# A change to a kernel

A Trainium2 kernel in Tile. Each change is traced through the code before it is run; then its result is given, and at the end why.

## The inputs

From the reference program:

~~~python
D_MODEL = 2048
BATCH = 1
SEQ = 256
DEPTH = 1
CHUNK = 64
GLA_HEADS = 4
GLA_DK = D_MODEL // 2 // GLA_HEADS
GLA_DV = D_MODEL // GLA_HEADS
GLA_RANK = 16
GLA_TAU = 16.0
GMLP_BLOCK = 128
GMLP_GROUPS = 4
GMLP_DG = D_MODEL // GMLP_GROUPS
D_FF = ((8 * D_MODEL + 3 * 256 - 1) // (3 * 256)) * 256
PLE_DIM = 256
ALPHA = (2 * DEPTH) ** 0.25
BETA = (8 * DEPTH) ** -0.25
LN_EPS = 1e-5
SPLIT_SIZES = (
    GLA_HEADS * GLA_DK,
    GLA_HEADS * GLA_DK,
    GLA_HEADS * GLA_DV,
    GLA_HEADS * GLA_DV,
    GLA_HEADS * GLA_RANK,
    D_MODEL,
    D_MODEL,
    D_MODEL,
    D_MODEL,
)
D_IN = sum(SPLIT_SIZES)
kernel_name = "hybrid_gla_gmlp_deepnorm_block"
_first_inputs = setup_inputs
_narrow_inputs = setup_inputs
~~~

The reference program's inputs, by name, type and shape:

~~~text
x: float32 [1, 256, 2048]
p: float32 [1, 1, 256, 256]
ln0_g: float32 [2048]
ln0_b: float32 [2048]
w_in: float32 [1, 2048, 14400]
b_in: float32 [1, 14400]
w_f2: float32 [1, 4, 16, 256]
b_f2: float32 [1, 4, 256]
gla_norm_g: float32 [1, 4, 512]
gmlp_ln_g: float32 [1, 4, 512]
gmlp_ln_b: float32 [1, 4, 512]
w_s: float32 [1, 4, 128, 128]
b_s: float32 [1, 4, 128]
w_o: float32 [1, 2048, 2048]
ln1_g: float32 [1, 2048]
ln1_b: float32 [1, 2048]
w_gu: float32 [1, 2048, 11264]
w_down: float32 [1, 5632, 2048]
w_pg: float32 [1, 2048, 2048]
b_pg: float32 [1, 2048]
w_pu: float32 [1, 256, 2048]
ln2_g: float32 [1, 2048]
ln2_b: float32 [1, 2048]
~~~

## The kernel

This version passes the check below. Parts that the changes do not touch are left out, as marked.

~~~python
from collections import deque
from contextlib import ExitStack
import concourse.bass as bass
import concourse.tile as tile
from concourse import mybir
from concourse.masks import make_identity
from concourse._compat import with_exitstack
F32 = mybir.dt.float32
F32R = mybir.dt.float32r
AF = mybir.ActivationFunctionType
ALU = mybir.AluOpType
P = 128
D = 2048
S = 256
NT = S // P
KT = D // P
CH = 64
NCH = S // CH
H = 4
DK = 256
DV = 512
R = 16
DFF = 5632
CB = 512
XC = 1024
KC = 2
S_V, S_IN, S_U0, S_GA, S_WO, S_PG, S_FF, S_DN = 2, 2, 0, 2, 2, 0, 3, 1
SOON = 150
NSLOT = 22
NT2 = 7
ET = mybir.EngineType
ALPHA = 2.0 ** 0.25
EPS = 1e-5
TAU = 16.0
C_Q, C_K, C_V, C_OG, C_FG, C_U, C_Z, C_GA, C_GB = (
    0, 1024, 2048, 4096, 6144, 6208, 8256, 10304, 12352)
@with_exitstack
def block_kernel(ctx: ExitStack, tc: tile.TileContext, x, p, ln0_g, ln0_b, w_in, b_in, w_f2, b_f2,
                 gla_norm_g, gmlp_ln_g, gmlp_ln_b, w_s, b_s, w_o, ln1_g, ln1_b, w_gu, w_down,
                 w_pg, b_pg, w_pu, ln2_g, ln2_b, out):
    nc = tc.nc
    ctx.enter_context(tc.manual_schedule(engines={ET.SP, ET.Pool}))
    x, out = x[0], out[0]
    p, w_in, b_in, w_f2, b_f2 = p[0, 0], w_in[0], b_in[0], w_f2[0], b_f2[0]
    gla_g = gla_norm_g[0].rearrange("h v -> (h v)")
    gm_g = gmlp_ln_g[0].rearrange("h v -> (h v)")
# ... lines 47 to 50 left out
    const = ctx.enter_context(tc.tile_pool(name="const", bufs=1))
    big = ctx.enter_context(tc.tile_pool(name="big", bufs=NSLOT))
    tmp = ctx.enter_context(tc.tile_pool(name="tmp", bufs=4))
    sm = ctx.enter_context(tc.tile_pool(name="sm", bufs=4))
    pacc = ctx.enter_context(tc.tile_pool(name="pacc", bufs=5, space=bass.MemoryType.PSUM))
    paux = ctx.enter_context(tc.tile_pool(name="paux", bufs=3, space=bass.MemoryType.PSUM))
    def slot(name, dt=F32):
        return big.tile([P, 2048], dt, tag="big", name=name)
    def t2(name):
        return tmp.tile([P, CB], F32, tag="t2", name=name, bufs=NT2)
    def tr(name):
        return tmp.tile([P, CB], F32R, tag="t2", name=name, bufs=NT2)
    def aux(name):
        return paux.tile([P, 512], F32, tag="aux", name=name)
    def acc(name):
        return pacc.tile([P, CB], F32, tag="acc", name=name)
    class Feat:
        def __init__(self, name, per=8, lo_apart=True):
            self.name, self.per, self.tiles = name, per, {}
        def _tile(self, i):
            if i not in self.tiles:
                if self.per == 8:
                    self.tiles[i] = (slot(f"{self.name}h{i}", F32R), slot(f"{self.name}l{i}", F32R))
                else:
                    b = slot(f"{self.name}{i}", F32R)
                    self.tiles[i] = (b[:, :1024], b[:, 1024:])
            return self.tiles[i]
        def at(self, k, a=0, b=S, n=1):
            o = (k % self.per) * S
            return tuple(x[:, o + a:o + b] for x in self._tile(k // self.per))
        def group(self, k, n):
            o = (k % self.per) * S
            return tuple(x[:, o:o + n * S].rearrange("p (k s) -> p k s", s=S)
                         for x in self._tile(k // self.per))
    rows_t = {}
    def rowvec(key, src, c0, b):
        k = key, b // 2
        if k not in rows_t:
            rows_t[k] = tmp.tile([P, 2 * CB], F32, tag="bc", name=f"{key}{b // 2}", bufs=2)
            o = c0 + b // 2 * 2 * CB
            nc.sync.dma_start(rows_t[k], src[o:o + 2 * CB].partition_broadcast(P))
        return rows_t[k][:, b % 2 * CB:(b % 2 + 1) * CB]
    def row2(name, srcs, i, b):
        k = name, b // 2
        if k not in rows_t:
            rows_t[k] = slot(f"{name}r{b // 2}")
            for j, src in enumerate(srcs):
                o = b // 2 * 1024
                nc.sync.dma_start(rows_t[k][:, j * 1024:(j + 1) * 1024],
                                  src[o:o + 1024].partition_broadcast(P))
        return rows_t[k][:, i * 1024 + b % 2 * CB:i * 1024 + (b % 2 + 1) * CB]
# ... lines 102 to 106 left out
    ident = const.tile([P, P], F32, name="ident")
    make_identity(nc, ident)
    mhalf = const.tile([P, 4], F32, name="mhalf")
    nc.vector.memset(mhalf, -0.5)
    warm = const.tile([P, 4], F32, name="warm")
    nc.scalar.activation(warm, mhalf, AF.Copy)
    ROW = {}
    cols = {}
    def load_rows(name, parts):
        rows = const.tile([P, P], F32, name=f"{name}_rows")
        nc.gpsimd.memset(rows, 0.0)
        cols[name] = const.tile([P, P], F32, name=f"{name}_cols")
        r0 = 0
        for key, src in parts:
            n = src.shape[0] // P
            eng = nc.scalar if name == "rows1" else nc.sync
            eng.dma_start(rows[r0:r0 + n, :], src.rearrange("(t q) -> t q", q=P))
            ROW[key] = (name, r0)
            r0 += n
        return rows
    ROWS1 = [("ln0g", ln0_g), ("ln0b", ln0_b)]
    ROWS2 = [("bqk", b_in[0:2048]), ("bf2", b_f2.rearrange("h d -> (h d)")), ("ln1g", ln1_g),
             ("ln1b", ln1_b), ("bs", b_s.rearrange("g i -> (g i)")), ("bfg", b_in[C_FG:C_FG + P])]
    rows1 = load_rows("rows1", ROWS1)
    def col(key, i, n=P):
        name, r0 = ROW[key]
        return cols[name][:n, r0 + i:r0 + i + 1]
    steps = []
    halves = []
    G = {}
    jobs = deque()
    state = {"load": 0, "split": 0, "use": 0, "raw": 0, "hl": 0}
    limit = {"raw": 3, "hl": 4}
    pair_open = {}
    pending = []
    def flush():
        while pending:
            pending.pop()()
    def run_jobs(n):
        with tc.high_priority(offset=SOON):
            while n > 0 and jobs:
                jobs.popleft()()
                n -= 1
    class Raw:
        def __init__(self):
            self.tile, self.left, self.name = None, 0, f"raw{len(halves)}"
    def add_half(raw, q, src, nk, ncol):
        halves.append((raw, q, src, nk, ncol))
        return len(halves)
    def add_step(split, use, need, free_raw=(), free_hl=None, hl=1):
        steps.append({"split": split, "use": use, "need": need, "free_raw": free_raw, "hl": hl,
                      "free_hl": 0, "out": None})
        i = len(steps) - 1
        if hl and free_hl is None:
            steps[i]["free_hl"] += 1
        return i
    def add_chunk(src, nk, ncol, consume, free_hl=None):
        if pair_open:
            raw, q = pair_open.pop("x"), 1
        else:
            raw, q = Raw(), 0
            pair_open["x"] = raw
        need = add_half(raw, q, src, nk, ncol)
        n = nk * ncol
        def split():
            return cut(raw.tile[:, q * 1024:q * 1024 + n], f"w{need}", n)
        return add_step(split, lambda w: consume(w[:, :n], w[:, 1024:1024 + n]), need,
                        (raw,) if q else (), free_hl)
    def cut(src, name, n=1024):
        w = slot(f"{name}_s", F32R)
        hi, lo = w[:, :n], w[:, 1024:1024 + n]
        if len(src.shape) == 3:
            hi, lo = (x.rearrange("p (a c) -> p a c", a=src.shape[1]) for x in (hi, lo))
        nc.scalar.activation(hi, src, AF.Copy)
        nc.vector.tensor_tensor(out=lo, in0=src, in1=hi.bitcast(F32), op=ALU.subtract)
        return w
    def load_one():
        raw, q, src, nk, ncol = halves[state["load"]]
        if raw.tile is None:
            raw.tile = slot(raw.name)
            state["raw"] += 1
        nc.sync.dma_start(raw.tile[:, q * 1024:q * 1024 + nk * ncol].rearrange(
            "p (k c) -> p k c", k=nk), src)
        state["load"] += 1
    def load_ready():
        return state["load"] < len(halves) and (
            halves[state["load"]][0].tile is not None or state["raw"] < limit["raw"])
    def split_one():
        st = steps[state["split"]]
        while state["load"] < st["need"]:
            load_one()
        st["out"] = st["split"]()
        state["hl"] += st["hl"]
        state["raw"] -= len(st["free_raw"])
        state["split"] += 1
    def split_ready():
        return state["split"] < len(steps) and (
            state["hl"] + steps[state["split"]]["hl"] <= limit["hl"])
    def ahead(nload, nsplit):
        while state["load"] < min(nload, len(halves)):
            load_one()
        while state["split"] < min(nsplit, len(steps)):
            split_one()
    pre = {}
    def before(c, fn):
        pre.setdefault(c, []).append(fn)
    def later(n, fn):
        before(state["use"] + n, fn)
    def consume(c):
        assert c == state["use"] and c < state["split"], (c, state)
        st = steps[c]
        st["use"](st["out"])
        state["hl"] -= st["free_hl"]
        state["use"] = c + 1
    def pump(upto=None):
        end = len(steps) if upto is None else upto
        while state["use"] < end:
# ... lines 224 to 237 left out
            run_jobs(2 if len(jobs) > 2 else 1)
    def wcols(w, c0, n=CB):
        return w[:, c0:c0 + n].rearrange("(kt p) c -> p kt c", p=P)
    def mm3(ps, xh, xl, wh, wl, start, stop, **kw):
        nc.tensor.matmul(ps, lhsT=xh, rhs=wh, start=start, stop=False, **kw)
        nc.tensor.matmul(ps, lhsT=xl, rhs=wh, start=False, stop=False, **kw)
        nc.tensor.matmul(ps, lhsT=xh, rhs=wl, start=False, stop=stop, **kw)
    def token_block(src, nk, xT, evac, name, held=None, halves=False):
        flush()
        st = {"w": {}}
        nchunk = (nk + KC - 1) // KC
        h0_, h1_ = held or (0, 0)
        def one(i, n, t, c0=0, c1=CB, ps=None):
            hi, lo = st["w"][i]
            ps = st["ps"][t] if ps is None else ps
            x = xT() if callable(xT) else xT
            for k in range(n):
                kk = i * KC + k
                xh, xl = x.at(kk, t * P, (t + 1) * P)
                mm3(ps[:, c0:c1], xh, xl, hi[:, k * CB + c0:k * CB + c1],
                    lo[:, k * CB + c0:k * CB + c1], kk == 0, kk == nk - 1)
        def size(i):
            return min(KC, nk - i * KC)
        def mk(i):
            def consume(hi, lo):
                if i == 0:
                    st["ps"] = [acc(f"{name}_{t}") for t in range(NT)]
                st["w"][i] = (hi, lo)
                keep = h0_ <= i < h1_
                final = i == nchunk - 1
                one(i, size(i), 0)
                if final:
                    if keep:
                        evac(0, st["ps"][0])
                    else:
                        jobs.append(lambda: evac(0, st["ps"][0]))
                if not keep:
                    one(i, size(i), 1)
                elif i == h1_ - 1 and halves:
                    for j in range(2):
                        ps = st["ps"][1] if j == 0 else acc(f"{name}_1b")
                        for ii in range(h0_, h1_):
                            one(ii, size(ii), 1, j * 256, (j + 1) * 256, ps)
                        evac(1, ps, half=j)
                elif i == h1_ - 1:
                    for ii in range(h0_, h1_):
                        one(ii, size(ii), 1)
                if final and not halves:
                    jobs.append(lambda: evac(1, st["ps"][1]))
            return consume
        for i in range(nchunk):
            keep = h0_ <= i < h1_
            n = add_chunk(src[:, i * KC:i * KC + size(i), :], size(i), CB, mk(i),
                          keep if keep else None)
            if keep and i == h1_ - 1:
                steps[n]["free_hl"] += h1_ - h0_
    def sums(xT, s, name):
        full = slot(f"{name}_full")
        per = xT.per
        for k in range(0, 2 * s, per):
            n = min(per, 2 * s - k)
            h, l = xT.group(k, n)
            nc.vector.tensor_tensor(out=full[:, k * S:(k + n) * S].rearrange("p (k s) -> p k s", s=S),
                                    in0=h.bitcast(F32), in1=l.bitcast(F32), op=ALU.add)
        v = full[:, :2 * s * S].rearrange("p (k o t m) -> p k o t m", o=2, t=2, m=P)
        a11, a12, a21, a22 = v[:, :, 0, 0], v[:, :, 1, 0], v[:, :, 0, 1], v[:, :, 1, 1]
        n = 4 * s * P
        f = slot(f"{name}_f")
        q = f[:, :n].rearrange("p (i k m) -> p i k m", i=4, m=P)
        nc.vector.scalar_tensor_tensor(out=q[:, 0], in0=a21, scalar=-1.0, in1=a22, op0=ALU.mult,
                                       op1=ALU.subtract)
        nc.vector.scalar_tensor_tensor(out=q[:, 1], in0=q[:, 0], scalar=-1.0, in1=a11, op0=ALU.mult,
                                       op1=ALU.subtract)
        nc.vector.tensor_tensor(out=q[:, 2], in0=a11, in1=a21, op=ALU.subtract)
        nc.vector.tensor_tensor(out=q[:, 3], in0=a12, in1=q[:, 1], op=ALU.subtract)
        if 2 * n <= 2048:
            w = slot(f"{name}_s", F32R)
            hi, lo = w[:, :n], w[:, 1024:1024 + n]
        else:
            hi, lo = slot(f"{name}_sh", F32R)[:, :n], slot(f"{name}_sl", F32R)[:, :n]
        nc.scalar.activation(hi, f[:, :n], AF.Copy)
        nc.vector.tensor_tensor(out=lo, in0=f[:, :n], in1=hi.bitcast(F32), op=ALU.subtract)
        return tuple(x.rearrange("p (i k m) -> p i k m", i=4, m=P) for x in (hi, lo))
    def pair_block(srcs, nk, xT, evacs, name, s, sT):
        npair = nk // 2
        st, B, wb = {}, {}, {}
        left = {"C11": npair, "C21": npair, "C12": npair, "C22": npair - s}
        raws = [Raw() for i in range(s)]
        need_of = {}
        def x_of():
            return xT() if callable(xT) else xT
        def mul(key, x, w):
            first = key not in B
            if first:
                B[key] = acc(f"{name}_{key}")
            ps = B[key]
            for j, ((xh, xl), (wh, wl)) in enumerate(zip(x, w)):
                for n, (a, b) in enumerate(((xh, wh), (xl, wh), (xh, wl))):
                    nc.tensor.matmul(ps, lhsT=a, rhs=b, start=first and j == 0 and n == 0,
                                     stop=n == 2, skip_group_check=True)
        def seed(key):
            B[key] = acc(f"{name}_{key}")
            with tc.high_priority(offset=SOON):
                nc.scalar.activation(B[key], B["C12"], AF.Copy)
        def keep(key, nm):
            st[nm] = t2(f"{name}_{nm}")
            with tc.high_priority(offset=SOON):
                nc.scalar.activation(st[nm], B[key], AF.Copy)
        def X(i, o, t):
            return x_of().at(2 * i + o, t * P, (t + 1) * P)
        def SX(q, i):
            h, l = sT()
            return h[:, q, i, :], l[:, q, i, :]
        def W(w, q=0):
            return w[:, q * CB:(q + 1) * CB], w[:, 1024 + q * CB:1024 + (q + 1) * CB]
        def done(key):
            left[key] -= 1
            if left[key] == 0:
                t, c = int(key[1]) - 1, int(key[2]) - 1
                jobs.append(lambda: evacs[c](t, B[key], st.get({"C21": "v", "C22": "p7"}.get(key))))
        def q(i, j, n=1):
            return raws[i].tile[:, j * CB:(j + n) * CB]
# ... lines 360 to 362 left out
            def split():
                w = cut(q(i, 0), f"{name}_a{i}", CB)
                r = raws[i].tile.rearrange("p (q c) -> p q c", c=CB)
                nc.vector.tensor_tensor(out=r[:, 0:4:2, :], in0=r[:, 0:4:3, :],
                                        in1=r[:, 2, :].unsqueeze(1).broadcast_to([P, 2, CB]),
                                        op=ALU.subtract)
                return w
            def use(w):
                mul("C12", [X(i, 0, 0)], [W(w)])
                if i == s - 1:
                    seed("C11")
            add_step(split, use, need_of[i])
        def sb(i):
            def p2(j):
                mul("C11", [X(j, 1, 0)], [W(wb[j], 0)])
                done("C11")
            def use(w):
                wb[i] = w
                mul("C21", [SX(2, i)], [W(w, 1)])
                if i:
                    p2(i - 1)
                if i == s - 1:
                    keep("C21", "p7")
                    p2(i)
            n = add_step(lambda: cut(q(i, 1, 2), f"{name}_b{i}"), use, need_of[i], (),
                         None if i == s - 1 else True)
            if i:
                steps[n]["free_hl"] += 1
        def sc(i):
            def split():
                nc.vector.tensor_tensor(out=q(i, 2), in0=q(i, 0), in1=q(i, 3), op=ALU.add)
                w = cut(q(i, 2), f"{name}_c{i}", CB)
                nc.vector.tensor_tensor(out=q(i, 1), in0=q(i, 1), in1=q(i, 2), op=ALU.subtract)
                return w
            def use(w):
                mul("C12", [SX(1, i)], [W(w)])
                if i == s - 1:
                    keep("C12", "v")
            add_step(split, use, need_of[i])
        def sd(i):
            def use(w):
                mul("C12", [SX(0, i)], [W(w, 0)])
                if i == s - 1:
                    seed("C22")
                mul("C21", [X(i, 1, 1)], [W(w, 1)])
                done("C21")
            add_step(lambda: cut(q(i, 0, 2), f"{name}_d{i}"), use, need_of[i])
        def se(i):
            def use(w):
                mul("C12", [SX(3, i)], [W(w)])
                done("C12")
            add_step(lambda: cut(q(i, 3), f"{name}_e{i}", CB), use, need_of[i], (raws[i],))
        def std(i, c):
            def consume(hi, lo):
                w = [(hi[:, o * CB:(o + 1) * CB], lo[:, o * CB:(o + 1) * CB]) for o in range(2)]
                for t in range(NT):
                    mul(f"C{t + 1}{c + 1}", [X(i, 0, t), X(i, 1, t)], w)
                    done(f"C{t + 1}{c + 1}")
            add_chunk(srcs[c][:, 2 * i:2 * i + 2, :], 2, CB, consume)
        c0 = [(lambda i=i: std(i, 0)) for i in range(s, npair)]
        c1 = [(lambda i=i: std(i, 1)) for i in range(s, npair)]
        if s:
            todo = [lambda i=i: sa(i) for i in range(s)] + [flush]
            todo += [lambda i=i: sb(i) for i in range(s)]
            todo.append(c0.pop(0))
            todo += [lambda i=i: sc(i) for i in range(s)]
            todo.append(c0.pop(0))
            todo += [lambda i=i: sd(i) for i in range(s)]
            for i in range(s):
                if c0:
                    todo.append(c0.pop(0))
                todo.append(lambda i=i: se(i))
                if len(c1) > 2 or not c0:
                    todo.append(c1.pop(0))
            todo += c0 + c1
        else:
            todo = [flush] + [f for x in zip(c0, c1) for f in x]
        for f in todo[:-1]:
            f()
        pending.append(todo[-1])
    def soon(n, fn):
        before(len(steps) + n, fn)
    def pairs(w, c0, xT, evac, name, s, sT, bs=(0, 2), vecs=()):
        for b in bs:
            for key, src, o in vecs:
                soon(8, lambda key=key, src=src, o=o, b=b: rowvec(key, src, o, b))
            pair_block((wcols(w, c0 + b * CB), wcols(w, c0 + (b + 1) * CB)), KT, xT,
                       (evac(b), evac(b + 1)), f"{name}{b}", s, sT)
    def rstd_of(var, n, name, eps_scale=None):
        v = sm.tile([P, 4], F32, tag="rs", name=f"{name}_v", bufs=6)
        if eps_scale is None:
            nc.vector.tensor_scalar(out=v[:, :n], in0=var, scalar1=EPS, scalar2=None, op0=ALU.add)
        else:
            nc.vector.tensor_scalar(out=v[:, :n], in0=var, scalar1=eps_scale, scalar2=EPS,
                                    op0=ALU.mult, op1=ALU.add)
        r = sm.tile([P, 4], F32, tag="rs", name=f"{name}_r", bufs=6)
        nc.gpsimd.tensor_tensor(out=r[:, :n], in0=v[:, :n], in1=mhalf[:, :n], op=ALU.pow)
        return r
    def ln_stats_part(stats, j, src):
        nc.vector.bn_stats(out=stats[:, j, :], in_=src)
    def ln_finish(stats, n, name):
        mv = sm.tile([P, 2], F32, tag="mv", name=f"{name}_mv", bufs=6)
        nc.vector.bn_aggr(out=mv, in_=stats[:, :n, :])
        return mv, rstd_of(mv[:, 1:2], 1, name)
    def stats_tile(name):
        return sm.tile([P, 4, 6], F32, tag="st", name=name, bufs=6)
    def transpose4(src, name):
        ps = aux(name)
        for i in range(4):
            nc.tensor.transpose(ps[:, i * P:(i + 1) * P], src[:, i * P:(i + 1) * P], ident)
        return ps
    def split_to(src, xT, k0, t, eng=nc.vector):
        oh, ol = (x[:, :, t * P:(t + 1) * P] for x in xT.group(k0, 4))
        pv = src.rearrange("p (k s) -> p k s", s=P)
        nc.scalar.activation(oh, pv, AF.Copy)
        eng.tensor_tensor(out=ol, in0=pv, in1=oh.bitcast(F32), op=ALU.subtract)
    def affine(eng, out, in_, key, k):
        if eng is nc.scalar:
            nc.scalar.activation(out, in_, AF.Identity, bias=col(key + "b", k), scale=col(key + "g", k))
        else:
            eng.tensor_scalar(out=out, in0=in_, scalar1=col(key + "g", k),
                              scalar2=col(key + "b", k), op0=ALU.mult, op1=ALU.add)
    def turn_gain(ps, key, c, name, eng):
        a = t2(name)
        for i in range(4):
            sl = slice(i * P, (i + 1) * P)
            affine(eng, a[:, sl], ps[:, sl], key, c * 4 + i)
        return a
    def ln_turn(src, xT, t, c, key, name):
        ps = transpose4(src[t][:, c * CB:(c + 1) * CB], f"{name}_ps{t}_{c}")
        a = turn_gain(ps, key, c, f"{name}_{t}_{c}", nc.scalar if c == 3 else nc.vector)
        split_to(a, xT, c * 4, t)
    def pair_ps(src, k0, name):
        ps = aux(f"{name}_ps{k0}")
        for i in range(2):
            for t in range(NT):
                nc.tensor.transpose(ps[:, i * S + t * P:i * S + (t + 1) * P],
                                    src[t][:, (k0 + i) * P:(k0 + i + 1) * P], ident)
        return ps
    def pair_gain(ps, k0, key, name, eng):
        a = t2(f"{name}_{k0}")
        for i in range(2):
            sl = slice(i * S, (i + 1) * S)
            affine(eng, a[:, sl], ps[:, sl], key, k0 + i)
        return a
    def pair_split(a, xT, k0):
        xh, xl = xT.at(k0, 0, 2 * S)
        nc.scalar.activation(xh, a, AF.Copy)
        nc.vector.tensor_tensor(out=xl, in0=a, in1=xh.bitcast(F32), op=ALU.subtract)
    def ln_norm(src, dst, st, name):
        mv, r = ln_finish(st, 4, name)
        nc.vector.tensor_scalar(out=dst, in0=src, scalar1=mv[:, 0:1], scalar2=r[:, 0:1],
                                op0=ALU.subtract, op1=ALU.mult)
    def residual(g, b, c, name):
        gt, bt = (row2(name, (g, b), i, c) for i in range(2))
        for t in range(NT):
            y = h0[t][:, c * CB:(c + 1) * CB]
            nc.gpsimd.tensor_tensor(out=y, in0=y, in1=gt, op=ALU.mult)
            nc.gpsimd.tensor_tensor(out=y, in0=y, in1=bt, op=ALU.add)
    h0 = xs
    h0T = Feat("h0T")
    st0 = [stats_tile(f"st0_{t}") for t in range(NT)]
    def turn_rows(name, rows):
        ps = aux(f"{name}_ps")
        nc.tensor.transpose(ps[:, :P], rows, ident)
        nc.scalar.activation(cols[name], ps[:, :P], AF.Copy)
    def keep_busy(n, name):
        ps = aux(name)
        for i in range(n):
            nc.tensor.transpose(ps[:, :P], ident, ident)
    wsT = tuple(const.tile([P, 512], F32R, name=f"wsT{i}") for i in range(2))
    def wf_job():
        wf = G["wf"] = slot("wf")[:64, :H * DK]
        nc.gpsimd.memset(wf, 0.0)
        for h in range(H):
            nc.sync.dma_start(wf[h * R:(h + 1) * R, h * DK:(h + 1) * DK], w_f2[h])
    def ws_job():
        ws = t2("ws")
        nc.sync.dma_start(ws.rearrange("p (g j) -> p g j", g=4), w_s.rearrange("g i j -> i g j"))
        ps = aux("wsT_ps")
        for g in range(4):
            nc.tensor.transpose(ps[:, g * P:(g + 1) * P], ws[:, g * P:(g + 1) * P], ident)
        wt = t2("wsT")
        nc.scalar.activation(wt, ps, AF.Copy)
        nc.vector.memset(wt.rearrange("p (g i) -> p g i", g=4)[CH:P, :, 0:CH], 0.0)
        nc.scalar.activation(wsT[0], wt, AF.Copy)
        nc.vector.tensor_tensor(out=wsT[1], in0=wt, in1=wsT[0].bitcast(F32), op=ALU.subtract)
    def s0():
        return G["s0"]
    def v_evac(b):
        def evac(t, ps, add=None):
            if "v" not in G:
                G["v"] = [[slot(f"v{i}_{tt}", F32R) for tt in range(NT)] for i in range(2)]
            a = t2(f"av{b}_{t}")
            if add is not None:
                nc.vector.tensor_tensor(out=a, in0=ps, in1=add, op=ALU.add)
                ps = a
            nc.vector.tensor_tensor(out=a, in0=ps, in1=rowvec("bv", b_in, C_V, b), op=ALU.add)
            vh, vl = (x[t][:, b * CB:(b + 1) * CB] for x in G["v"])
            nc.scalar.activation(vh, a, AF.Copy)
            nc.vector.tensor_tensor(out=vl, in0=a, in1=vh.bitcast(F32), op=ALU.subtract)
        return evac
    for b in range(2):
        token_block(wcols(w_in, C_V + b * CB), KT, h0T, v_evac(b), f"v{b}", held=(0, 2) if b == 0 else None)
    if S_V:
        before(len(steps) - 4, lambda: G.update(s0=sums(h0T, S_V, "sv")))
        before(len(steps), lambda: limit.update(raw=4, hl=5))
        pairs(w_in, C_V, h0T, v_evac, "v", S_V, s0, (2,), [("bv", b_in, C_V)])
        flush()
        before(len(steps), lambda: limit.update(raw=3, hl=4))
    else:
        for b in range(2, 4):
            token_block(wcols(w_in, C_V + b * CB), KT, h0T, v_evac(b), f"v{b}")
    for c in range(4):
        before(30 + 5 * c, lambda c=c: residual(ln0_g, ln0_b, c, "ln0"))
    before(10, lambda: G.update(rows2=load_rows("rows2", ROWS2)))
    before(14, lambda: turn_rows("rows2", G["rows2"]))
    before(14, wf_job)
    before(26, ws_job)
    def start():
        mv, r, nb = [None] * NT, [None] * NT, [None] * NT
        def stats(t, c0, c1):
            for c in range(c0, c1):
                ln_stats_part(st0[t], c, xs[t][:, c * CB:(c + 1) * CB])
        def norm_dve(t):
            nb[t] = sm.tile([P, 1], F32, tag="nb", name=f"ln0_nb{t}")
            nc.vector.scalar_tensor_tensor(out=nb[t], in0=mv[t][:, 0:1], scalar=-1.0,
                                           in1=r[t][:, 0:1], op0=ALU.mult, op1=ALU.mult)
            nc.vector.tensor_scalar(out=h0[t][:, :1024], in0=h0[t][:, :1024], scalar1=mv[t][:, 0:1],
                                    scalar2=r[t][:, 0:1], op0=ALU.subtract, op1=ALU.mult)
        def norm_act(t):
            for c in (2, 3):
                sl = slice(c * CB, (c + 1) * CB)
                nc.scalar.activation(h0[t][:, sl], h0[t][:, sl], AF.Identity, bias=nb[t],
                                     scale=r[t][:, 0:1])
        def quad(t, c=0):
            return transpose4(h0[t][:, c * CB:(c + 1) * CB], f"h0t_ps{t}_{c}")
# ... lines 600 to 615 left out
        mv[1], r[1] = ln_finish(st0[1], 4, "ln0_1")
        a0 = turn_gain(q0, "ln0", 0, "h0t_0", nc.vector)
        norm_dve(1)
        ahead(4, 1)
        split_to(a0, h0T, 0, 0, nc.gpsimd)
        q1 = quad(1)
        ps = pair_ps(h0, 4, "h0t")
        a1 = turn_gain(q1, "ln0", 0, "h0t_1", nc.vector)
        ahead(4, 2)
        a = pair_gain(ps, 4, "ln0", "h0t", nc.scalar)
        split_to(a1, h0T, 0, 1, nc.gpsimd)
        pair_split(a, h0T, 4)
        consume(0)
        for c in range(1, 8):
# ... lines 630 to 635 left out
            if k0 < KT:
                a = pair_gain(ps, k0, "ln0", "h0t", nc.vector if c % 2 else nc.scalar)
                ahead(c + 4, c + 2)
                pair_split(a, h0T, k0)
            else:
                ahead(c + 4, c + 3)
    with tc.manual_schedule():
        start()
    fgT = const.tile([64, S], F32, name="fgT")
    def fg_consume(i):
        def consume(hi, lo):
            if i == 0:
                G["fg_ps"] = aux("fg_ps")
            ps = G["fg_ps"][:, :S]
            for k in range(8):
                kk = i * 8 + k
                mm3(ps, hi[:, k * P:(k + 1) * P], lo[:, k * P:(k + 1) * P],
                    *h0T.at(kk), kk == 0, kk == KT - 1)
            if i == 1:
                nc.scalar.activation(fgT, ps[:64], AF.Identity, bias=col("bfg", 0, 64))
                decay_steps()
        return consume
    for i in range(2):
        add_chunk(wcols(w_in, C_FG, P)[:, i * 8:(i + 1) * 8, :], 8, P, fg_consume(i))
    def decay_logits():
        G["qk"] = [slot("qT"), slot("kT")]
# ... lines 662 to 677 left out
    def decay_log(i):
        lg = G["dec"][1]
        sl = slice((i % 2) * 1024, (i % 2 + 1) * 1024)
        if i < 2:
            nc.scalar.activation(lg[:, sl], lg[:, sl], AF.Exp, scale=-1.0)
        else:
            nc.scalar.activation(lg[:, sl], lg[:, sl], AF.Ln, bias=1.0)
    def decay_scan(tl):
        mn, lg = G["dec"]
        for n in range(NCH):
            a = slice(tl * S + n * CH, tl * S + (n + 1) * CH)
            nc.vector.tensor_tensor_scan(out=mn[:, a], data0=mn[:, a], data1=lg[:, a],
                                         initial=0.0, op0=ALU.add, op1=ALU.subtract)
    def decay_ends():
        cum = G["dec"][0].rearrange("p (t n c) -> p t n c", n=NCH, c=CH)
        be = const.tile([P, 8, NCH], F32, name="be")
        nc.vector.tensor_copy(be, cum[:, :, :, CH - 1])
        es = const.tile([P, 8, NCH, NCH], F32, name="es")
# ... lines 696 to 703 left out
    def decay_exp(i):
        (mn, lg), be = G["dec"], G["be"]
        n = 4 * NCH
        sl = slice(i * 1024, (i + 1) * 1024)
        bev = be.rearrange("p t n -> p (t n)")[:, i * n:(i + 1) * n].unsqueeze(2).broadcast_to([P, n, CH])
        m = mn[:, sl].rearrange("p (g c) -> p g c", c=CH)
        nc.vector.tensor_tensor(out=m, in0=bev, in1=m, op=ALU.subtract)
        later(3, lambda: nc.scalar.activation(lg[:, sl], mn[:, sl], AF.Exp, scale=1.0 / TAU))
    def decay_steps():
        later(2, decay_logits)
        for i, n in enumerate((4, 5, 7, 8)):
            later(n, lambda i=i: decay_log(i))
        for i in range(8):
            later(9 + i, lambda i=i: decay_scan(i))
        later(17, decay_ends)
        for i in range(2):
            later(18 + 2 * i, lambda i=i: decay_exp(i))
    def feat_block(c0, evac, name):
        st = {}
        src = wcols(w_in, c0)
        def mk(i):
            def consume(hi, lo):
                if i == 0:
                    st["ps"] = [pacc.tile([P, CB], F32, tag="acc", name=f"{name}_{t}")
                                for t in range(2)]
                for k in range(KC):
                    kk = i * KC + k
                    for f in range(4):
                        o = k * CB + f * P
                        ps = st["ps"][f // 2][:, (f % 2) * S:(f % 2 + 1) * S]
                        mm3(ps, hi[:, o:o + P], lo[:, o:o + P], *h0T.at(kk),
                            kk == 0 and f % 2 == 0, kk == KT - 1, skip_group_check=True)
                if i == KT // KC - 1:
# ... lines 737 to 741 left out
    def q_evac(b):
        def evac(f, ps):
            for j in range(2):
                tl = b * 4 + f * 2 + j
                nc.scalar.activation(G["qk"][0][:, tl * S:(tl + 1) * S], ps[:, j * S:(j + 1) * S],
                                     AF.Identity, bias=col("bqk", tl))
        return evac
    def k_evac(b):
        def evac(f, ps):
            for j in range(2):
                tl = b * 4 + f * 2 + j
                nc.vector.scalar_tensor_tensor(
                    out=G["qk"][1][:, tl * S:(tl + 1) * S], in0=ps[:, j * S:(j + 1) * S],
                    scalar=col("bqk", 8 + tl),
                    in1=G["dec"][1][:, tl * S:(tl + 1) * S], op0=ALU.add, op1=ALU.mult)
            if b == 1 and f == 1:
                for h in range(H):
                    jobs.append(lambda h=h: gla_query(h))
                    jobs.append(lambda h=h: gla_scores(h))
                    jobs.append(lambda h=h: gla_out(h))
# ... lines 762 to 794 left out
        def q(tl, n):
            return G["qk"][0][:, (2 * h + tl) * S + n * CH:(2 * h + tl) * S + (n + 1) * CH]
        def k(tl, m):
            return G["qk"][1][:, (2 * h + tl) * S + m * CH:(2 * h + tl) * S + (m + 1) * CH]
# ... lines 799 to 812 left out
    def gla_out(h):
# ... lines 814 to 818 left out
        ss = sm.tile([P, 4], F32, tag="ss", name=f"ss{h}")
# ... lines 820 to 829 left out
        for t in range(NT):
            nc.vector.scalar_tensor_tensor(out=ya[t][:, hs], in0=pso[t], scalar=r[:, t:t + 1],
                                           in1=gbc, op0=ALU.mult, op1=ALU.mult)
    def biased(t, ps, key, src, c0, b, add=None):
        a = t2(f"a_{key}{b}_{t}")
        if add is not None:
            nc.vector.tensor_tensor(out=a, in0=ps, in1=add, op=ALU.add)
            ps = a
        nc.vector.tensor_tensor(out=a, in0=ps, in1=rowvec(f"b_{key}", src, c0, b), op=ALU.add)
        return a
    def og_evac(b):
        def evac(t, ps, add=None):
            a = biased(t, ps, "og", b_in, C_OG, b, add)
            nc.scalar.activation(a, a, AF.Silu)
            y = G["ya"][t][:, b * CB:(b + 1) * CB]
            nc.vector.tensor_tensor(out=y, in0=y, in1=a, op=ALU.mult)
        return evac
    soon(4, lambda: rowvec("b_og", b_in, C_OG, 0))
    for b in range(2):
        token_block(wcols(w_in, C_OG + b * CB), KT, h0T, og_evac(b), f"og{b}")
    n_act = len(steps) - 2
    before(len(steps) - 3, lambda: G.update(s0=sums(h0T, S_IN, "s0")))
    before(len(steps), lambda: limit.update(raw=4, hl=5))
    pairs(w_in, C_OG, h0T, og_evac, "og", S_IN, s0, (2,), [("b_og", b_in, C_OG)])
    def gm_row(i, b):
        return row2("gm", (gm_g, gm_b), i, b)
    def z_evac(b):
        def evac(t, ps, add=None):
            if b == 0 and t == 0:
                G["yb"] = [slot(f"yb{t}") for t in range(NT)]
            a = biased(t, ps, "z", b_in, C_Z, b, add)
            nc.scalar.activation(a, a, AF.Gelu)
            st = stats_tile(f"zst{b}_{t}")
            nc.vector.bn_stats(out=st[:, 0, :], in_=a)
            mv, r = ln_finish(st, 1, f"zln{b}_{t}")
            nc.vector.scalar_tensor_tensor(out=a, in0=a, scalar=mv[:, 0:1],
                                           in1=gm_row(0, b), op0=ALU.subtract,
                                           op1=ALU.mult)
            nc.vector.scalar_tensor_tensor(out=a, in0=a, scalar=r[:, 0:1],
                                           in1=gm_row(1, b), op0=ALU.mult, op1=ALU.add)
            w = []
            def parts():
                ah, al = tr(f"zh{b}_{t}"), tr(f"zl{b}_{t}")
                nc.scalar.activation(ah, a, AF.Copy)
                nc.vector.tensor_tensor(out=al, in0=a, in1=ah.bitcast(F32), op=ALU.subtract)
                w.extend((ah, al))
            def mix():
                ah, al = w
                po = aux(f"sg{b}_{t}")
                gs = slice(b * P, (b + 1) * P)
                mm3(po, wsT[0][:, gs], wsT[1][:, gs], ah, al, True, True)
                nc.scalar.activation(G["yb"][t][:, b * CB:(b + 1) * CB], po, AF.Identity,
                                     bias=col("bs", b))
            later(7, parts)
            later(11, mix)
        return evac
    soon(8, lambda: gm_row(0, 0))
    pairs(w_in, C_Z, h0T, z_evac, "z", 0, s0, (0,), [("b_z", b_in, C_Z)])
    soon(8, lambda: gm_row(0, 2))
    pairs(w_in, C_Z, h0T, z_evac, "z", 0, s0, (2,), [("b_z", b_in, C_Z)])
    def yb_evac(key, c0, b, fn):
        def evac(t, ps, add=None):
            a = biased(t, ps, key, b_in, c0, b, add)
            nc.scalar.activation(a, a, fn)
            y = G["yb"][t][:, b * CB:(b + 1) * CB]
            nc.vector.tensor_tensor(out=y, in0=y, in1=a, op=ALU.mult)
        return evac
    pairs(w_in, C_U, h0T, lambda b: yb_evac("u", C_U, b, AF.Gelu), "u", S_U0, s0, (0,), [("b_u", b_in, C_U)])
    pairs(w_in, C_U, h0T, lambda b: yb_evac("u", C_U, b, AF.Gelu), "u", S_IN, s0, (2,),
          [("b_u", b_in, C_U)])
    pairs(w_in, C_GB, h0T, lambda b: yb_evac("gb", C_GB, b, AF.Sigmoid), "gb", S_IN, s0, (0, 2), [("b_gb", b_in, C_GB)])
    def ga_evac(b):
        def evac(t, ps, add=None):
            if "mT" not in G:
                G["mT"] = Feat("mT")
            a = biased(t, ps, "ga", b_in, C_GA, b, add)
            nc.scalar.activation(a, a, AF.Sigmoid)
            cs = slice(b * CB, (b + 1) * CB)
            nc.vector.tensor_tensor(out=a, in0=a, in1=G["ya"][t][:, cs], op=ALU.mult)
            nc.vector.tensor_tensor(out=a, in0=a, in1=G["yb"][t][:, cs], op=ALU.add)
            def tr():
                split_to(transpose4(a, f"mtp{b}_{t}"), G["mT"], b * 4, t)
            jobs.append(tr)
        return evac
    before(len(steps), lambda: limit.update(raw=3, hl=4))
    pairs(w_in, C_GA, h0T, ga_evac, "ga", S_GA, s0, (0,), [("b_ga", b_in, C_GA)])
    soon(2, lambda: rowvec("b_ga", b_in, C_GA, 2))
    for b in range(2, 4):
        token_block(wcols(w_in, C_GA + b * CB), KT, h0T, ga_evac(b), f"ga{b}")
    st1 = [stats_tile(f"st1_{t}") for t in range(NT)]
    def wo_evac(b):
        def evac(t, ps, add=None):
            r = h0[t][:, b * CB:(b + 1) * CB]
            nc.vector.scalar_tensor_tensor(out=r, in0=r, scalar=ALPHA, in1=ps, op0=ALU.mult, op1=ALU.add)
            if add is not None:
                nc.vector.tensor_tensor(out=r, in0=r, in1=add, op=ALU.add)
            ln_stats_part(st1[t], b, r)
            if b == 3:
                ln_norm(h0[t], h0[t], st1[t], f"ln1_{t}")
        return evac
    before(len(steps) - 5, lambda: G.update(sm=sums(G["mT"], S_WO, "sm")))
    before(len(steps), lambda: limit.update(raw=4, hl=5))
    pairs(w_o, 0, lambda: G["mT"], wo_evac, "wo", S_WO, lambda: G["sm"], (0,))
    flush()
    before(len(steps), lambda: limit.update(raw=3, hl=4))
    for b in range(2, 4):
        token_block(wcols(w_o, b * CB), KT, lambda: G["mT"], wo_evac(b), f"wo{b}",
                    held=(4, 8) if b == 3 else None)
    class PT:
        def __init__(self, x):
            self.x = x
        def at(self, k, a=0, b=S):
            return tuple(x[:, k * S + a:k * S + b] for x in self.x)
    def p_job():
        pT = tr("pT0"), tr("pT1")
        G["pT"] = PT(pT)
        pin = t2("pin").rearrange("p (t c) -> p t c", t=NT)
        nc.sync.dma_start(pin, p.rearrange("(t q) c -> q t c", q=P))
        ps = aux("pT_ps")
        for k in range(2):
            for t in range(NT):
                nc.tensor.transpose(ps[:, k * S + t * P:k * S + (t + 1) * P],
                                    pin[:, t, k * P:(k + 1) * P], ident)
        nc.scalar.activation(pT[0], ps, AF.Copy)
        nc.vector.tensor_tensor(out=pT[1], in0=ps, in1=pT[0].bitcast(F32), op=ALU.subtract)
    before(len(steps) - 16, p_job)
    def pu_evac(b):
        def evac(t, ps):
            if "pu" not in G:
                G["pu"] = [slot(f"pu{t}") for t in range(NT)]
            nc.scalar.activation(G["pu"][t][:, b * CB:(b + 1) * CB], ps, AF.Copy)
        return evac
# ... lines 962 to 965 left out
    def h1T_get():
        return h1T["x"]
    def turn1(t, c):
        if "x" not in h1T:
            h1T["x"] = Feat("h1T")
        ln_turn(h0, h1T["x"], t, c, "ln1", "h1t")
    for c in range(4):
        before(n_pu - 2 + c // 2, lambda c=c: turn1(0, c))
        before(n_pu + 1 + min(c, 2), lambda c=c: turn1(1, c))
    r1 = h0
    def s1():
        return G["s1"]
    def pg_evac(b):
        def evac(t, ps, add=None):
            cs = slice(b * CB, (b + 1) * CB)
            a = biased(t, ps, "pg", b_pg, 0, b, add)
            nc.scalar.activation(a, a, AF.Sigmoid)
            nc.vector.tensor_tensor(out=a, in0=a, in1=G["pu"][t][:, cs], op=ALU.mult)
            nc.vector.scalar_tensor_tensor(out=r1[t][:, cs], in0=r1[t][:, cs], scalar=ALPHA, in1=a,
                                           op0=ALU.mult, op1=ALU.add)
        return evac
    silu_t = {}
    def gate_evac(j):
        def evac(t, ps, add=None):
            a = t2(f"gt{j}_{t}")
            if add is not None:
                nc.vector.tensor_tensor(out=a, in0=ps, in1=add, op=ALU.add)
                ps = a
            nc.scalar.activation(a, ps, AF.Silu)
            silu_t[(j, t)] = a
        return evac
    def up_evac(j, part, k0):
        def evac(t, ps, add=None):
            if ("act", part) not in G:
                G["act", part] = Feat(f"act{part}_", 4)
            act = G["act", part]
            a = silu_t.pop((j, t))
            if add is not None:
                u = t2(f"up{j}_{t}")
                nc.vector.tensor_tensor(out=u, in0=ps, in1=add, op=ALU.add)
                ps = u
            nc.vector.tensor_tensor(out=a, in0=a, in1=ps, op=ALU.mult)
            def tr():
                split_to(transpose4(a, f"atp{j}_{t}"), act, k0, t)
            jobs.append(tr)
        return evac
    st2 = [sm.tile([P, 8, 6], F32, tag="st8", name=f"st2_{t}", bufs=2) for t in range(NT)]
    def load_gb2():
        G["gb2"] = [slot(f"gb2_{i}") for i in range(2)]
        nc.sync.dma_start(G["gb2"][0], ln2_g.partition_broadcast(P))
        nc.sync.dma_start(G["gb2"][1], ln2_b.partition_broadcast(P))
    def ln2_out(t):
# ... lines 1018 to 1020 left out
        nb = sm.tile([P, 1], F32, tag="nb", name=f"ln2_nb{t}")
        nc.vector.scalar_tensor_tensor(out=nb, in0=mv[:, 0:1], scalar=-1.0, in1=r[:, 0:1],
                                       op0=ALU.mult, op1=ALU.mult)
        for c in (3, 0, 1, 2):
            sl = slice(c * CB, (c + 1) * CB)
            if c == 3:
                nc.scalar.activation(y[:, sl], y[:, sl], AF.Identity, bias=nb, scale=r[:, 0:1])
                nc.gpsimd.tensor_tensor(out=y[:, sl], in0=y[:, sl], in1=g[:, sl], op=ALU.mult)
                nc.gpsimd.tensor_tensor(out=y[:, sl], in0=y[:, sl], in1=b[:, sl], op=ALU.add)
            else:
                nc.vector.scalar_tensor_tensor(out=y[:, sl], in0=y[:, sl], scalar=mv[:, 0:1],
                                               in1=g[:, sl], op0=ALU.subtract, op1=ALU.mult)
# ... lines 1033 to 1037 left out
    def down_evac(b, last):
        def evac(t, ps, add=None, half=None):
            c0, c1 = (0, CB) if half is None else (half * 256, (half + 1) * 256)
            r = r1[t][:, b * CB:(b + 1) * CB]
            nc.vector.tensor_tensor(out=r[:, c0:c1], in0=r[:, c0:c1], in1=ps[:, c0:c1], op=ALU.add)
            if add is not None:
                nc.vector.tensor_tensor(out=r, in0=r, in1=add, op=ALU.add)
            if last:
                for c in range(c0, c1, 256):
                    nc.vector.bn_stats(out=st2[t][:, (b * CB + c) // 256, :], in_=r[:, c:c + 256])
                if b == 3 and c1 == CB:
                    ln2_out(t)
        return evac
    for c in range(4):
        soon(5 + 3 * c, lambda c=c: residual(ln1_g, ln1_b, c, "ln1"))
    soon(3, lambda: rowvec("b_pg", b_pg, 0, 0))
    for b in range(4):
        if b == 2:
            soon(3, lambda: rowvec("b_pg", b_pg, 0, 2))
        token_block(wcols(w_pg, b * CB), KT, h1T_get, pg_evac(b), f"pg{b}",
                    held=(0, 4) if b == 0 else None)
    before(len(steps) - 8, lambda: G.update(s1=sums(h1T["x"], S_FF, "s1")))
    j = 0
    for part, npair in enumerate((3, 3, 3, 2)):
        k_first = j * 4
        before(len(steps), lambda: limit.update(raw=S_FF + 2, hl=5))
        for i in range(npair):
            pair_block((wcols(w_gu, j * CB), wcols(w_gu, DFF + j * CB)), KT, h1T_get,
                       (gate_evac(j), up_evac(j, part, i * 4)), f"gu{j}", S_FF, s1)
            j += 1
        before(len(steps) + (npair - 1) * 2, lambda: run_jobs(100))
        src = [w_down[k_first * P:(k_first + npair * 4) * P, b * CB:(b + 1) * CB].rearrange(
            "(kt p) c -> p kt c", p=P) for b in range(4)]
        act = lambda part=part: G["act", part]
        if S_DN:
            before(len(steps) - 6, lambda part=part: G.update(sd=sums(G["act", part], S_DN, f"sd{part}")))
            before(len(steps), lambda: limit.update(raw=4, hl=5))
        for b in (0, 2):
            if S_DN and (part < 3 or b == 0):
                pair_block(src[b:b + 2], npair * 4, act,
                           (down_evac(b, part == 3), down_evac(b + 1, part == 3)),
                           f"dn{part}_{b}", S_DN, lambda: G["sd"])
        if part < 3 and S_DN:
            continue
        for b in range(2 if S_DN else 0, 4):
            last = part == 3 and b == 3
            if last:
                before(len(steps) - 6, load_gb2)
            token_block(src[b], npair * 4, act, down_evac(b, part == 3),
                        f"dn{part}_{b}", held=(0, 4) if last else None, halves=last)
    pump(8)
    with tc.manual_schedule(engines={ET.Activation}):
        pump(n_act)
    pump()
    run_jobs(100)
_INS = ["x", "p", "ln0_g", "ln0_b", "w_in", "b_in", "w_f2", "b_f2", "gla_norm_g", "gmlp_ln_g",
        "gmlp_ln_b", "w_s", "b_s", "w_o", "ln1_g", "ln1_b", "w_gu", "w_down", "w_pg", "b_pg",
        "w_pu", "ln2_g", "ln2_b"]
_OUTS = [((1, 256, 2048), "float32")]
def kernel(**inputs):
# ... lines 1098 to 1104 left out
    for name in _INS:
        a = _np.ascontiguousarray(inputs[name])
        arrays[f"in_{name}_dram"] = a
        args.append(nc.dram_tensor(f"in_{name}_dram", a.shape, _mybir.dt.from_np(a.dtype),
                                   kind="ExternalInput").ap())
    for i, (shape, dtype) in enumerate(_OUTS):
        dt = _mybir.dt.from_np(_np.dtype(dtype))
        args.append(nc.dram_tensor(f"out_{i}_dram", shape, dt, kind="ExternalOutput").ap())
# ... lines 1113 to 1118 left out
~~~

## The check

Each version is built for the chip and then run in the instruction-level simulator with its race detector on. The run must end, and the outputs must be finite and agree with the reference within bounds. A version can fail by a data race, a semaphore race, a deadlock, NaN or inf, wrong values, a read of memory that it has not written, or a refusal by the build. The simulator fills memory that was never written with NaN and refuses most reads of bytes that still belong to an earlier tile. Tile gives a tile its slot at its first write; tiles of one tag take their slots in the order in which the code first writes them, while other ready work may be reordered; a deadlock over slots is found when the kernel is built.

## Change 1, to the kernel above

~~~diff
--- before.py
+++ after.py
@@ -24,7 +24,7 @@
 CB = 512
 XC = 1024
 KC = 2
-S_V, S_IN, S_U0, S_GA, S_WO, S_PG, S_FF, S_DN = 2, 2, 0, 2, 2, 0, 3, 1
+S_V, S_OG, S_Z, S_U, S_GB, S_GA, S_WO, S_FF, S_DN = 2, 3, 2, 3, 3, 2, 2, 3, 2
 SOON = 150
 NSLOT = 22
 NT2 = 7
@@ -442,8 +442,9 @@
         pending.append(todo[-1])
     def soon(n, fn):
         before(len(steps) + n, fn)
-    def pairs(w, c0, xT, evac, name, s, sT, bs=(0, 2), vecs=()):
+    def pairs(w, c0, xT, evac, name, s, sT, bs=(0, 2), vecs=(), raw=None, hl=5):
         for b in bs:
+            before(len(steps), lambda: limit.update(raw=raw or max(s + 2, 3), hl=hl))
             for key, src, o in vecs:
                 soon(8, lambda key=key, src=src, o=o, b=b: rowvec(key, src, o, b))
             pair_block((wcols(w, c0 + b * CB), wcols(w, c0 + (b + 1) * CB)), KT, xT,
@@ -565,8 +566,8 @@
     for b in range(2):
         token_block(wcols(w_in, C_V + b * CB), KT, h0T, v_evac(b), f"v{b}", held=(0, 2) if b == 0 else None)
     if S_V:
-        before(len(steps) - 4, lambda: G.update(s0=sums(h0T, S_V, "sv")))
-        before(len(steps), lambda: limit.update(raw=4, hl=5))
+        before(len(steps) - 8, lambda: limit.update(raw=4))
+        before(len(steps) - 5, lambda: G.update(s0=sums(h0T, S_V, "sv")))
         pairs(w_in, C_V, h0T, v_evac, "v", S_V, s0, (2,), [("bv", b_in, C_V)])
         flush()
         before(len(steps), lambda: limit.update(raw=3, hl=4))
@@ -574,7 +575,7 @@
         for b in range(2, 4):
             token_block(wcols(w_in, C_V + b * CB), KT, h0T, v_evac(b), f"v{b}")
     for c in range(4):
-        before(30 + 5 * c, lambda c=c: residual(ln0_g, ln0_b, c, "ln0"))
+        before(62 + 5 * c, lambda c=c: residual(ln0_g, ln0_b, c, "ln0"))
     before(10, lambda: G.update(rows2=load_rows("rows2", ROWS2)))
     before(14, lambda: turn_rows("rows2", G["rows2"]))
     before(14, wf_job)
@@ -848,9 +849,8 @@
     for b in range(2):
         token_block(wcols(w_in, C_OG + b * CB), KT, h0T, og_evac(b), f"og{b}")
     n_act = len(steps) - 2
-    before(len(steps) - 3, lambda: G.update(s0=sums(h0T, S_IN, "s0")))
-    before(len(steps), lambda: limit.update(raw=4, hl=5))
-    pairs(w_in, C_OG, h0T, og_evac, "og", S_IN, s0, (2,), [("b_og", b_in, C_OG)])
+    before(len(steps) - 3, lambda: G.update(s0=sums(h0T, max(S_OG, S_U, S_GB), "s0")))
+    pairs(w_in, C_OG, h0T, og_evac, "og", S_OG, s0, (2,), [("b_og", b_in, C_OG)])
     def gm_row(i, b):
         return row2("gm", (gm_g, gm_b), i, b)
     def z_evac(b):
@@ -884,7 +884,7 @@
             later(11, mix)
         return evac
     soon(8, lambda: gm_row(0, 0))
-    pairs(w_in, C_Z, h0T, z_evac, "z", 0, s0, (0,), [("b_z", b_in, C_Z)])
+    pairs(w_in, C_Z, h0T, z_evac, "z", S_Z, s0, (0,), [("b_z", b_in, C_Z)])
     soon(8, lambda: gm_row(0, 2))
     pairs(w_in, C_Z, h0T, z_evac, "z", 0, s0, (2,), [("b_z", b_in, C_Z)])
     def yb_evac(key, c0, b, fn):
@@ -894,10 +894,10 @@
             y = G["yb"][t][:, b * CB:(b + 1) * CB]
             nc.vector.tensor_tensor(out=y, in0=y, in1=a, op=ALU.mult)
         return evac
-    pairs(w_in, C_U, h0T, lambda b: yb_evac("u", C_U, b, AF.Gelu), "u", S_U0, s0, (0,), [("b_u", b_in, C_U)])
-    pairs(w_in, C_U, h0T, lambda b: yb_evac("u", C_U, b, AF.Gelu), "u", S_IN, s0, (2,),
+    pairs(w_in, C_U, h0T, lambda b: yb_evac("u", C_U, b, AF.Gelu), "u", 0, s0, (0,), [("b_u", b_in, C_U)])
+    pairs(w_in, C_U, h0T, lambda b: yb_evac("u", C_U, b, AF.Gelu), "u", S_U, s0, (2,),
           [("b_u", b_in, C_U)])
-    pairs(w_in, C_GB, h0T, lambda b: yb_evac("gb", C_GB, b, AF.Sigmoid), "gb", S_IN, s0, (0, 2), [("b_gb", b_in, C_GB)])
+    pairs(w_in, C_GB, h0T, lambda b: yb_evac("gb", C_GB, b, AF.Sigmoid), "gb", S_GB, s0, (0, 2), [("b_gb", b_in, C_GB)])
     def ga_evac(b):
         def evac(t, ps, add=None):
             if "mT" not in G:
@@ -911,8 +911,7 @@
                 split_to(transpose4(a, f"mtp{b}_{t}"), G["mT"], b * 4, t)
             jobs.append(tr)
         return evac
-    before(len(steps), lambda: limit.update(raw=3, hl=4))
-    pairs(w_in, C_GA, h0T, ga_evac, "ga", S_GA, s0, (0,), [("b_ga", b_in, C_GA)])
+    pairs(w_in, C_GA, h0T, ga_evac, "ga", S_GA, s0, (0,), [("b_ga", b_in, C_GA)], 3, 4)
     soon(2, lambda: rowvec("b_ga", b_in, C_GA, 2))
     for b in range(2, 4):
         token_block(wcols(w_in, C_GA + b * CB), KT, h0T, ga_evac(b), f"ga{b}")
@@ -928,7 +927,6 @@
                 ln_norm(h0[t], h0[t], st1[t], f"ln1_{t}")
         return evac
     before(len(steps) - 5, lambda: G.update(sm=sums(G["mT"], S_WO, "sm")))
-    before(len(steps), lambda: limit.update(raw=4, hl=5))
     pairs(w_o, 0, lambda: G["mT"], wo_evac, "wo", S_WO, lambda: G["sm"], (0,))
     flush()
     before(len(steps), lambda: limit.update(raw=3, hl=4))
@@ -1065,7 +1063,8 @@
             pair_block((wcols(w_gu, j * CB), wcols(w_gu, DFF + j * CB)), KT, h1T_get,
                        (gate_evac(j), up_evac(j, part, i * 4)), f"gu{j}", S_FF, s1)
             j += 1
-        before(len(steps) + (npair - 1) * 2, lambda: run_jobs(100))
+        before(len(steps) + (2 * S_DN + 1 + (npair - 2) * 2 if S_DN else (npair - 1) * 2),
+               lambda: run_jobs(100))
         src = [w_down[k_first * P:(k_first + npair * 4) * P, b * CB:(b + 1) * CB].rearrange(
             "(kt p) c -> p kt c", p=P) for b in range(4)]
         act = lambda part=part: G["act", part]
~~~

### Trace

**Step 1. Hunks in order.**
1. Constants: S_V stays 2; og, u(2) and gb go from 2 to 3; z(0) from 0 to 2; S_DN from 1 to 2.
2. `pairs` now queues a `limit.update` per block: raw = max(s+2, 3), hl = 5.
3. V: raw=4 at step 8, and `sums` at step 11 instead of 12.
4. `residual(ln0)` moves from steps 30..45 to 62..77 (tag "big", SP and Pool).
5. `s0` is built with s=3 (tag "big").
6. z(0) uses `s0`.
7. u and gb use the new constants.
8. ga passes raw 3, hl 4 explicitly.
9. wo's explicit limit is dropped.
10. The `run_jobs(100)` index before the down blocks changes.

**Step 2. Names.** S_IN, S_U0 and S_PG vanish. Every printed user is rewritten: og, `s0`, u and gb. S_PG has no printed user.

**Step 3. `sums` with s=3.** The loop `range(0, 6, 8)` makes one trip of n=6, and `full` receives 6·256 = 1536 columns. `n = 4*s*P` = 1536, so 2n = 3072 > 2048 and the separate `_sh` and `_sl` slots are taken. The views are [P, 4, 3, 128]. `s1` already follows this path with S_FF = 3. ga with s=2 reads i = 0, 1 of the same tensor, and each i is computed independently, so the values match.

**Step 4. `sums` on `act` with s=2.** per = 4 and 2s = 4 give one group(0, 4), wholly in act tile 0. That tile comes from the first gate/up block of the part. The call sits at L-6, where L is `len(steps)` before the down block. A gate/up block has 15 + 10 = 25 steps, so even in part 3 (two blocks) the first block's transposes were emitted long before. The tile is written.

**Step 5. Down block order, s=2.** From L: sa0, sa1, the pending gate/up chunk at L+2, sb0, sb1, std(2,0) at L+5, sc0, sc1, std(3,0) at L+8, sd0, sd1, then std(4,0) at L+11 when npair is 6. Are act tiles ready?
- Three gate/up blocks: `run_jobs(100)` at L+4+1+2 = L+7. The first reader of tile 2 (k=8) is std(4,0) at L+11. std(2,0) and std(3,0) read tile 1, which is older.
- Two gate/up blocks: `run_jobs(100)` at L+5. std(2,0) at L+5 reads k=4, tile 1, the newest.

The last C22 contribution is at L+2, so its evac is queued by then, and the `tr` jobs it appends drain in the same loop. The old index for two blocks, L+2 with s=1, would sit before the chunk that completes C22 here at that very step; the new one is needed. That a `before` function runs ahead of its own step lies in the left-out part of `pump`. The uses `before(len(steps), limit...)` and `turn1` fit that reading.

**Step 6. Down block list for part 3.** nk = 8, npair = 4, s = 2: c0 and c1 hold two entries each. Both c0 pops happen, then se0, std(2,1), se1, std(3,1), and the last goes to `pending`. No pop meets an empty list. `left`: C11 = 2 from p2 + 2; C21 = 2 from sd + 2; C12 = 2 from se + 2; C22 = 4-2 = 2. The counts close. C22 is seeded at sd1, before std(2,1), and `v` is kept at sc1, before sd0 adds to C12. Four std halves leave `pair_open` even. `token_block` starts with `flush()`.

**Step 7. Strassen in z(0).** `z_evac` accepts `add` and `biased` applies it. C11 and C21 finish at relative step 18, C12 and C22 at 22. Does tag "t2" (7 buffers) run out? p7 is live from 4 and v from 7. a00 arrives at 18; a01 at 19 frees v; a10 at 22; a11 at 23 frees p7, leaving 4. Parts at 26 leave 5; those at 27 touch 7 and leave 6. At 30, `mix` of a00 was registered before `parts` of a10, so two buffers are freed first. The peak is 7, which fits.

**Step 8. PSUM seeds.** The Trainium skill's PSUM page says ScalarE writes do not change the written-bits, so a seeded bank needs them set by its earlier user. Printed acc users fill all 512 columns by matmul: token blocks, products and feature blocks (`f%2` covers both halves). The halved last block comes after every seed. The new z(0) seeds inherit set bits.

**Step 9. Big slots, 22 of them, in the V phase.** At step 11: h0 2, h0T 4, v 4, raw 4, hl 4, sums 3 = 21. Later the sum tile 1, wf 1, raw 4, hl 5 give 21. The old schedule added an ln0 row tile here; the new one leaves a slot spare.

**Step 10. Slots at 62 to 77.** h0 2, h0T 4, v 4, qk 2, dec 2, raw 3, hl 4 = 21, plus one ln0 row tile = 22. At 72 the second row tile is live until 77, while `gla_*` jobs run and `ya` appears. Could Pool, in program order, hold residual work ahead of a GLA `pow` and close a cycle? The row DMA needs a slot. Four hl tiles are already split, and each is released by PE matmuls that need only PSUM accumulators and h0T, not SP or Pool. So the row tile obtains a slot and the residual proceeds. How many slots GLA adds is in left-out lines, so the full total is unknown; no printed wait closes a cycle. h0 itself is next read by `wo_evac`, far later, and h0T was built before.

**Step 11. Slots from og to ga.**
- og: h0 2, h0T 4, ya 2, s0 2, raw 5, hl 5 = 20.
- z(0): raw 4, hl 5, gm 1 = 20 at the first evac; yb is first written later, in `mix`.
- z(2): raw 3, second gm tile after the first's last reader: at most 22.
- u(2) and gb: 12 fixed + 10 = 22, gm gone.
- ga: fixed 12 + 7 = 19; s0's last reader se1 is at relative 15, before mT's first pair at 20.

The larger raw limit does not exceed the pool, and the two-slot `s0` dies before mT grows.

**Step 12. Slots in the feed-forward.** sums for s=2 takes the same three tiles as s=1. Down: r1 2, h1T 4, s1 2, act 3, sd 1, raw 4, hl 5 = 21.

**Step 13. Accuracy.** More products pass through sums in fp32, each split high/low. Gate/up already runs at s=3, so no larger error class appears.

**Step 14. Weighing.** No wrong order, unwritten read or over-full tag was found in printed code. The riskiest new access is std(2,0) of the last down block reading act tile 1 at L+5, closed by `before(len(steps) + (2 * S_DN + 1 + (npair - 2) * 2 ...), lambda: run_jobs(100))`. The remaining risk is slot pressure during GLA at 72 to 77, a possible build-time deadlock. The forecast is a pass.

Verdict before the run: it passes the check (chance of passing: 77 in 100).

### Result

The version passed the check.

## Why change 1 passed

A near version read memory that it had not written, or went out of bounds:

~~~text
RuntimeError: Attempt to read data for sbuf tensor act3_1_11987 (id: 1387) accessed memory that's potentially conflicting with
  - w540_s_11841 (line 58, id: 1371)
~~~

From that version to this one:

~~~diff
--- before.py
+++ after.py
@@ -1064,5 +1064,6 @@
                        (gate_evac(j), up_evac(j, part, i * 4)), f"gu{j}", S_FF, s1)
             j += 1
-        before(len(steps) + (npair - 1) * 2, lambda: run_jobs(100))
+        before(len(steps) + (2 * S_DN + 1 + (npair - 2) * 2 if S_DN else (npair - 1) * 2),
+               lambda: run_jobs(100))
         src = [w_down[k_first * P:(k_first + npair * 4) * P, b * CB:(b + 1) * CB].rearrange(
             "(kt p) c -> p kt c", p=P) for b in range(4)]
~~~

The easiest place to break is part 3, where `npair` is 2. With `S_DN` = 2 the down block at L = `len(steps)` runs sa0, sa1, then the pending gate/up chunk at L+2, sb0, sb1, and std(2,0) at L+5. That last step reads k=4 and k=5, which is tile 1 of `act3_`, for both token halves.

The chunk at L+2 completes C12 and C22. Only then are their `up_evac` jobs queued, and each of those queues its own `tr`, which writes half of the tile. The new index, L + 2·2 + 1 + 0 = L+5, drains all of them before that reader.

The near version has `(npair - 1) * 2`, so it drains at L+2, ahead of that chunk. The printed `run_jobs(2 if len(jobs) > 2 else 1)` then likely takes one evac after L+2, one after L+3 and one `tr` after L+4, leaving the t=1 `tr` unwritten. The message fits: reading `act3_1` met bytes of `w540_s`, an earlier split tile. That half was missing is likely; the message names only the tile.

With `S_DN` = 1 the chunk sat at L+1, so L+2 was late enough. Three-block parts drained at L+4, after L+2. The rule comes from the code's emission order and the message.

On a chip. No chip run of this version is shown, and a pass in the simulator leaves that open.

The trace in hindsight. The forecast was right. Step 5 decided it: it placed the pending chunk at L+2, the reader at L+5 and the drain at L+5, and said that the old index falls before the chunk that completes C22. The near version's message confirms the tile; that the reader is std(2,0) follows from the code's order, as the message names no reader. The recount gives the same 25 steps per gate/up block, std(4,0) at L+11, and three tiles from `sums` on `act`. Step 5 rests on the left-out part of `pump` for functions running ahead of their step; the near failure and the pass support it. Step 10 left the GLA slot total open; the pass settles only that this build finds no slot deadlock. Step 13 judged accuracy without a number; the pass settles it for these inputs.

To carry over. When a change lengthens the lead-in of a block that holds back the previous block's last chunk, recount where that chunk lands and check that the job drain comes after it and no later than the first reader of its output, for the smallest block count too.
